# A change to a kernel

A Trainium2 kernel in raw Bass. Each change is traced through the code before it is run; then its result is given, and at the end why.

## The inputs

From the reference program:

~~~python
D_MODEL = 1024
BATCH = 1
SEQ = 512
DEPTH = 2
HEAD_DIM = 64
SB_HEADS = D_MODEL // HEAD_DIM
SW_Q_HEADS = D_MODEL // HEAD_DIM
SW_KV_HEADS = max(1, SW_Q_HEADS // 8)
SW_GROUP = SW_Q_HEADS // SW_KV_HEADS
SW_IN = (SW_Q_HEADS + 2 * SW_KV_HEADS) * HEAD_DIM
WINDOW = 128
BLOCK = 128
ROPE_THETA = 500000.0
ROT_DIM = HEAD_DIM // 4
D_FF = ((8 * D_MODEL // 3 + 255) // 256) * 256
N_MIXERS = 2
N_SB_LAYERS = (DEPTH + 1) // 2
N_SW_LAYERS = DEPTH // 2
EPS = 1e-6
GRID_W = 64
CTX_LEN = 256
A_HEADS = D_MODEL // (2 * HEAD_DIM)
A_WIDTH = A_HEADS * 2 * HEAD_DIM
A_IN_WIDTH = 4 * A_WIDTH
B_HEADS = D_MODEL // HEAD_DIM
B_KV_HEADS = 4
B_GROUP = B_HEADS // B_KV_HEADS
B_WIDTH = B_HEADS * HEAD_DIM
B_KV_WIDTH = B_KV_HEADS * HEAD_DIM
B_IN_WIDTH = 2 * B_WIDTH + 2 * B_KV_WIDTH
MIX_WIDTH = A_WIDTH
Q_BLOCK = 128
BAND = Q_BLOCK + 2 * WINDOW
ROPE_THETA_2 = 10000.0
NORM_EPS = 1e-6
SUBLN_EPS = 1e-5
NEG_INF = -1e30
ATTN_SCALE = HEAD_DIM ** -0.5
N_B_LAYERS = DEPTH // 2
def setup_inputs(seed=0):
    out = dict(first_inputs(seed))
    for name, value in second_inputs(seed + 1).items():
        if name != "x":
            out[name + "_2"] = value
    return out
def setup_inputs(seed=0):
    import zlib
    import numpy as np
    out = dict(_drawn_inputs(seed))
    spreads = {}
    factors = {'sw_q_gain': 8.0,
     'sw_k_gain': 8.0,
     'sw_sinks': 8.0,
     'b_mod_2': 5.761,
     'norm_g_2': 6.971,
     'a_lambda_q1_2': 7.677,
     'a_lambda_k1_2': 8.0,
     'a_subln_g_2': 8.0,
     'b_sink_2': 8.0,
     'final_g_2': 2.732}
    for name, (base, spread) in spreads.items():
        noise = np.random.default_rng([zlib.crc32(name.encode()), seed]).standard_normal(out[name].shape)
        drawn = base * np.exp(spread * noise) if base else spread * noise
        out[name] = __import__('jax').numpy.asarray(drawn.astype(out[name].dtype))
    for name, factor in factors.items():
        out[name] = (out[name] * factor).astype(out[name].dtype)
    return out
~~~

## The kernel

This version passes the check below. Parts that the changes do not touch are left out, as marked.

~~~python
from collections import namedtuple
from contextlib import ExitStack
import numpy as np
import concourse.bass as bass
from concourse import mybir
ALU = mybir.AluOpType
ACT = mybir.ActivationFunctionType
AX_X = mybir.AxisListType.X
F32 = mybir.dt.float32
F32R = mybir.dt.float32r
I32 = mybir.dt.int32
P = 128
D_MODEL = 1024
KT = D_MODEL // P
SEQ = 512
NBLK = SEQ // P
CTX = 256
KEYS = CTX + SEQ
HEAD = 64
# ... lines 20 to 23 left out
SCALE = HEAD ** -0.5
SLOTS = 4
MOD_RAWS = 3
MOD_LOADS = 12
RAWS = 2
START = 1
# ... lines 30 to 35 left out
LN_EXP = "natural_log_exp_and_others"
LAM_INIT = 0.2
F_IDENT, F_ROT_SW, F_ROT_AX, F_HEADMEAN, F_MEAN1024, F_MEAN128, F_DUP0, F_DUP1 = range(8)
R_IDENT, R_UPPER, R_ONES, R_SW_PREV, R_CAUSAL, R_B_PREV = range(6)
# ... lines 40 to 42 left out
def shape_constants():
    r = np.arange(P)
    row, col = r[:, None], r[None, :]
# ... lines 46 to 84 left out
class Stage:
    def __init__(self, kind, slot0, uses, layer=0, j=0, w=None, gated=False, ctx=False, gain=0,
                 who="x", mod=False):
        self.kind, self.slot0, self.uses = kind, slot0, uses
        self.layer, self.j, self.w, self.gated, self.ctx = layer, j, w, gated, ctx
        self.gain, self.who, self.mod = gain, who, mod
class Plan:
    def __init__(self):
        self.stages = []
# ... lines 94 to 96 left out
    def stage(self, kind, lead=0, fixed=0, times=0, count=(), **kw):
        st = Stage(kind, self.slot0, list(self.uses), **kw)
# ... lines 99 to 101 left out
        st.loop_slot0, st.loop_uses = self.slot0, list(self.uses)
# ... lines 103 to 105 left out
        st.before = dict(self.numbers)
        st.n = {name: self.numbers[name] for name in count}
        for name in count:
            self.numbers[name] += 1
        st.end_slot0, st.end_uses = self.slot0, list(self.uses)
        self.stages.append(st)
def half(st, t, it=0):
    slot = (st.slot0 + t) % SLOTS
    return slot, st.uses[slot] + t // SLOTS + it
def loop_half(st, t, it):
    slot = (st.loop_slot0 + t) % SLOTS
    return slot, st.loop_uses[slot] + it
def make_plan():
    plan = Plan()
    def norm(gain, **kw):
# ... lines 121 to 133 left out
    plan.stage("sw", lead=2, fixed=2, times=4)
    plan.stage("out", lead=8, w="sw", count=("res",))
    ffn(1, 1)
    norm(48, mod=True, layer=0)
    norm(48, mod=True, layer=0, who="c")
    plan.stage("diff", fixed=4, times=8)
    plan.stage("out", lead=8, w="o0", gated=True, layer=0, ctx=True, count=("res", "cres"))
    norm(56, mod=True, layer=1)
    norm(56, mod=True, layer=1, who="c")
    plan.stage("band", lead=4, fixed=2, times=8)
    plan.stage("out", lead=8, w="o1", gated=True, layer=1, count=("res",))
# ... lines 145 to 153 stand in the diff
    def more(st):
        return st is not last_out
    def tiled(w):
        return w.rearrange("(k p) n -> p k n", p=P)
    w_gate_up = [[tiled(a["ffn_w_gate_up"][l, j]) for j in range(2)] for l in range(2)]
    w_down = [[tiled(a["ffn_w_down"][l, j]) for j in range(2)] for l in range(2)]
    w_mod = [tiled(a["w_mod_2"][l]) for l in range(2)]
# ... lines 161 to 164 left out
    with ExitStack() as ctx:
        def sb(name, shape, dt=F32):
            return ctx.enter_context(nc.sbuf_tensor(name, shape, dt))
        def sem(name):
            return ctx.enter_context(nc.semaphore(name))
        x = sb("x", [P, KT, SEQ])
        xc = sb("xc", [P, KT, CTX])
        act_h, act_l = sb("act_h", [P, KT, SEQ], F32R), sb("act_l", [P, KT, SEQ], F32R)
        raw = sb("raw", [P, RAWS, 1024])
        wh, wl = sb("wh", [P, SLOTS, 1024], F32R), sb("wl", [P, SLOTS, 1024], F32R)
# ... lines 175 to 178 left out
        diag = sb("diag", [P, 2, P])
# ... lines 180 to 191 left out
        def scoped(*tensors):
            with ExitStack() as local:
                return [local.enter_context(nc.sbuf_tensor(n, s, d)) for n, s, d in tensors]
# ... lines 195 to 225 left out
        actc_h, actc_l = scoped(("actc_h", [P, KT, CTX], F32R), ("actc_l", [P, KT, CTX], F32R))
# ... lines 227 to 234 left out
        (yt, yrows) = scoped(("yt", [P, KT, SEQ], F32), ("yrows", [P, NBLK, D_MODEL], F32))
        ps = ctx.enter_context(nc.psum_tensor("ps", [P, 8, SEQ], F32))
        psf = ps[:, :, :].rearrange("p b f -> p (b f)")
# ... lines 238 to 246 left out
        def by(engine, names, prefix=""):
            got = [sem(prefix + name) for name in names.split()]
            counted[engine] += got
            return got[0] if len(got) == 1 else got
        def family(prefix, **names):
            return {name: by(engine, name, prefix + "_")
                    for engine, listed in names.items() for name in listed.split()}
        def start(engine, which):
            for semaphore in counted[which]:
                engine.nop().then_inc(semaphore, START)
        landed = [sem(f"landed{s}") for s in range(SLOTS)]
        hi_done = [by("act", f"hi_done{s}") for s in range(SLOTS)]
        lo_done = [by("dve", f"lo_done{s}") for s in range(SLOTS)]
        product = [by("pe", f"product{s}") for s in range(SLOTS)]
        ms_done = by("pe", "ms_done")
        ln_done, r_done, xhi_done = by("act", "ln_done r_done xhi_done")
# ... lines 263 to 269 stand in the diff
        setup_in, small, tables = sem("setup_in"), sem("small"), sem("tables")
        tr_done, consts_done, rows_zero = sem("tr_done"), sem("consts_done"), sem("rows_zero")
        sc_done = sem("sc_done")
        mod_landed = [sem(f"mod_landed{b}") for b in range(MOD_RAWS)]
        mod_used, mod_turned = by("pe", "mod_used mod_turned")
        mod_copied = by("act", "mod_copied")
        lam_sum, lam_exp = sem("lam_sum"), sem("lam_exp")
        trig, dve_link = sem("trig"), sem("dve_link")
        etr_done, rows_out, out_sem = sem("etr_done"), sem("rows_out"), sem("out_sem")
        B = record(**family("sb", pool="zero", pe="vtr z cum pv", act="qh kh vt vh e1 ln sph e2 wh oh",
                   dve="ql kl vl zout zc sp0 sp spl sub0 sub wl ol"))
# ... lines 281 to 293 left out
        def load(sp, src, slot, n, partner, own=0):
            sp.wait_ge(lo_done[slot], START + own)
            if partner is not None:
                sp.wait_ge(lo_done[partner[0]], START + partner[1])
            if not isinstance(n, int) and isinstance(partner[1], int):
                sp.wait_ge(lo_done[slot], START + n)
            dst = raw[:, slot % RAWS, :]
            if len(src.shape) == 3:
                dst = dst.rearrange("p (k n) -> p k n", k=src.shape[1])
            sp.dma_start(dst, src).then_inc(landed[slot], 16)
# ... lines 304 to 307 left out
        def split_lo(dve, slot, n):
            dve.wait_ge(hi_done[slot], START + n + 1)
            dve.tensor_tensor(wl[:, slot, :], raw[:, slot % RAWS, :], f32(wh[:, slot, :]),
                              ALU.subtract).then_inc(lo_done[slot], 1)
        def three_pass(pe, bank, w_lo, w_hi, r_lo, r_hi, start, stop, skip=False):
# ... lines 313 to 319 stand in the diff
                if norm is not None:
                    pe.wait_ge(xlo_done, START + 8 * norm + k + 1)
                last = three_pass(pe, bank, wtile(wl, slot, k), wtile(wh, slot, k), rl[:, k, :],
                                  rh[:, k, :], k == 0, k == KT - 1)
# ... lines 324 to 329 stand in the diff
                last.then_inc(product[slot], 1)
        def square(act, st, n, who="x"):
            up, sq, acc, src, w = ((xup_done, sq_done, acc_done, x, SEQ) if who == "x" else
                                   (cup_done, csq_done, cacc_done, xc, CTX))
            b = 8 * st.n["res" if who == "x" else "cres"] + n
            act.wait_ge(up, START + b + 1)
            if b >= 2:
# ... lines 337 to 354 stand in the diff
            return None if isinstance(n, int) and n < 0 else (slot, n + 1)
        def loop_partner(st, t, it, fixed):
            other = (t + 2) % SLOTS
            slot = (st.loop_slot0 + other) % SLOTS
# ... lines 359 to 363 left out
        def _(sp):
            for dst, src in (
# ... lines 366 to 372 left out
                sp.dma_start(dst, src).then_inc(setup_in, 16)
# ... lines 374 to 379 left out
            for st in stages:
                if st.kind == "mod":
                    for n in range(MOD_LOADS):
                        if n >= MOD_RAWS:
                            sp.wait_ge(mod_used, START + n - MOD_RAWS + 1)
# ... lines 385 to 407 left out
                elif st.kind == "sw":
                    for t in range(2):
                        ring_load(st, w_sw_in[:, :, bass.ds(D_MODEL + t * P, P)], t)
                    with sp.Fori(0, 4) as i:
                        for t in range(2):
                            loop_load(st, w_sw_in[:, :, bass.ds(i * 256 + t * P, P)], t, i, 2)
                elif st.kind == "diff":
                    with sp.Fori(0, 8) as i:
                        for t in range(4):
                            loop_load(st, w_a_in[:, :, bass.ds(i * P + t * D_MODEL, P)], t, i, 4)
                elif st.kind == "band":
                    for t in range(4):
                        ring_load(st, w_b_in[:, :, bass.ds(D_MODEL + 256 * (t % 2) + P * (t // 2), P)], t)
# ... lines 421 to 429 stand in the diff
            pool.wait_ge(rows_zero, 2)
            ng = a["norm_gains"].rearrange("l j (k n) -> (l j k) n", n=P)
            for dst, src in (
# ... lines 433 to 441 left out
                    (sinks[:, 0, :], a["sw_sinks"].to_broadcast([P, 16])),
                    (sinks[:, 1, :], a["b_sink_2"].to_broadcast([P, 16])),
                    (lam4[:, 0, :], a["a_lambda_q1_2"].to_broadcast([P, HEAD])),
                    (lam4[:, 1, :], a["a_lambda_k1_2"].to_broadcast([P, HEAD])),
                    (lam4[:, 2, :], a["a_lambda_q2_2"].to_broadcast([P, HEAD])),
# ... lines 447 to 460 stand in the diff
                        pool.memset(f32(t[:, :, :]), 0.0).then_inc(B.zero, 1)
                if st.kind in ("sw", "band"):
                    w, cfg = (W["sw"], sw) if st.kind == "sw" else (W["bw"], bw)
                    pool.wait_ge(xlo_done, START + 8 * st.before["norm"])
                    for t in (cfg.vz_h, cfg.vz_l):
                        pool.memset(f32(t[:, :, :]), 0.0).then_inc(w.zero, 1)
                if st.kind == "sw":
                    pool.dma_start(tmp[:, 4, :].bitcast(I32), a["positions"].to_broadcast([P, SEQ])).then_inc(tables, 16)
                if st.kind in ("diff", "band"):
                    if st.kind == "diff":
                        pool.wait_ge(xlo_done, START + 8 * st.before["norm"])
# ... lines 472 to 485 left out
        DIFF_BANKS = ((ps[:, 3, :], ps[:, 4, 0:CTX]), (ps[:, 5, :], ps[:, 6, CTX:]),
# ... lines 487 to 501 left out
        def _(pe):
            start(pe, "pe")
            def transposes(bank, src, n):
                for b in range(n):
                    last = pe.transpose(psf[:, bank * SEQ + b * P:bank * SEQ + (b + 1) * P],
                                        src(b), fconst(F_IDENT))
                return last
            def setup():
# ... lines 510 to 512 left out
                for k in range(KT):
                    pe.wait_ge(xup_done, START + k + 1)
                    transposes(k, lambda b: crows[:, b, k * P:(k + 1) * P], 2).then_inc(tr_done, 1)
                pe.wait_ge(small, 16 * 17)
                pe.wait_ge(cup_done, START + 2)
                transposes(0, lambda b: vrows[:, :], 1)
                transposes(1, lambda b: brows[:, :], 1).then_inc(tr_done, 1)
            def modulation(st):
                pe.wait_ge(sc_done, 2)
                pe.wait_ge(consts_done, 3)
                for n in range(MOD_LOADS):
# ... lines 524 to 526 left out
                    for k in range(KT):
                        last = pe.matmul(ps[0:2, 2 + n % 4, :], silu_rows[:, k, :], mod_raw[:, n % MOD_RAWS, k, :],
# ... lines 529 to 531 left out
                for c in range(48):
                    last = pe.transpose(psf[:, 2 * c:2 * c + 2], mod_rows[0:2, c * P:(c + 1) * P],
                                        kf[0:2, F_IDENT * P:F_IDENT * P + 2])
                last.then_inc(mod_turned, 1)
            def norm(st):
                who_c = st.who == "c"
# ... lines 538 to 544 left out
            def ffn(st):
# ... lines 546 to 554 left out
                def down(t, it, ks, first=False, final=False):
# ... lines 556 to 558 left out
                    for n in range(KT):
                        if first and n == 4:
                            pe.wait_ge(hf_done, START + FT * (f + 1))
                        for u in range(2):
                            last = three_pass(pe, ps[:, (4 + n) % 8, :], wtile(wl, slots[u][0], n),
# ... lines 564 to 577 left out
            def stick_breaking(st):
# ... lines 579 to 585 left out
                def scores(i, e):
# ... lines 587 to 591 left out
                    for j in range(NBLK):
                        last = three_pass(pe, psf[:, zoff[j]:zoff[j] + SEQ - j * P],
# ... lines 594 to 596 left out
                def running_sums(i, e):
                    pe.wait_ge(B.spl, START + i * 2 + e + 1)
                    for j in range(NBLK):
                        n = SEQ - j * P
                        for p, part in enumerate((sp_l, sp_h)):
                            last = pe.matmul(psf[:, coff[j]:coff[j] + n], kr[:, R_UPPER, :],
                                             part[:, zoff[j]:zoff[j] + n], start=p == 0, stop=j == NBLK - 1 and p == 1)
                            for j2 in range(j + 1, NBLK):
                                n2 = SEQ - j2 * P
                                last = pe.matmul(psf[:, coff[j] + n - n2:coff[j] + n], kr[:, R_ONES, :],
# ... lines 607 to 609 left out
                def attend(i, e):
                    pe.wait_ge(B.wl, START + i * 2 + e + 1)
# ... lines 612 to 614 left out
                    for j in range(NBLK):
                        n = SEQ - j * P
                        vz = [t[:, j, e * P:(e + 1) * P] for t in (sbvz_l, sbvz_h)]
                        last = three_pass(pe, ps[:, 5, j * P:], vz[0], vz[1], w_l[:, zoff[j]:zoff[j] + n],
                                          w_h[:, zoff[j]:zoff[j] + n], e == 0 and j == 0,
                                          e == 1 and j == NBLK - 1, skip=True)
                    last.then_inc(B.pv, 1)
# ... lines 622 to 661 left out
            def window(st, w, cfg, tiles_of, normed):
                m = st.before["norm"] - 1
                has_ctx = cfg.ctx_len > 0
                rot = F_ROT_SW if normed else F_ROT_AX
                tiles_n = cfg.keys // P
                for m2 in range(cfg.kvs // 2):
                    if m2:
                        pe.wait_ge(w.rp, m2 + w.base.rp)
# ... lines 670 to 679 stand in the diff
                    rope(w, m2, rot, 5, 6, normed)
                    pe.wait_ge(w.rp, m2 + 1 + w.base.rp)
                    if has_ctx:
                        pe.wait_ge(w.kc, m2 + 1 + w.base.kc)
                    for g in range(2):
                        last = pe.matmul(ps[:, g, :], fconst(F_DUP0 + g), tmp[:, 3, :], start=True, stop=True)
                        if has_ctx:
                            last = pe.matmul(ps[:, 2, g * CTX:(g + 1) * CTX], fconst(F_DUP0 + g),
                                             tmp[:, 1, 0:CTX], start=True, stop=True)
                        last.then_inc(w.dup, 1)
                    pe.wait_ge(w.vf, m2 + 1 + w.base.vf)
                    pe.wait_ge(w.kdc, 2 * m2 + 2 + w.base.kdc)
                    vf = cfg.pr[:, :, :].rearrange("p a b -> p (a b)")
                    transposes(2, lambda b: vf[:, b * P:(b + 1) * P], tiles_n).then_inc(w.vtr, 1)
                def scores(i, u, c, k):
# ... lines 695 to 702 left out
                    for col, tile, n in pieces(tiles):
                        here = [(q * P, mask) for q, (_, mask) in enumerate(tiles)
                                if mask is not None and col <= q * P < col + n * P]
                        dst = psf[:, region(k) + col:region(k) + col + n * P]
                        last = three_pass(pe, dst, cfg.q_l[r, j * P:(j + 1) * P],
# ... lines 708 to 710 left out
                        for q, (mcol, mask) in enumerate(here):
                            last = pe.matmul(psf[:, region(k) + mcol:region(k) + mcol + P],
                                             kr[:, R_IDENT, :], kr[:, mask, :], start=False,
                                             stop=q == len(here) - 1)
                    last.then_inc(w.sc, 1)
# ... lines 716 to 719 left out
                def values(c, k):
# ... lines 721 to 726 left out
                    for b, (tile, _) in enumerate(tiles):
                        v = slice(HEAD * (1 - e), HEAD * (1 - e) + P)
                        last = three_pass(pe, ps[:, 7, j * P:(j + 1) * P], cfg.vz_l[:, tile, v],
# ... lines 730 to 732 left out
                    last.then_inc(w.pvd, 1)
# ... lines 734 to 744 left out
                def chunk(i, u, more_queries):
# ... lines 746 to 751 left out
                    for k in range(STEPS):
# ... lines 753 to 757 left out
                        if more_queries:
# ... lines 759 to 764 left out
                            if k >= 6 and has_ctx:
                                gate(c2, range(4 * k - 24, 4 * k - 20))
                query(0, 0, 0)
                rope(w, cfg.kvs // 2, rot, 5, 6, normed)
                if has_ctx:
                    gate(0)
# ... lines 771 to 783 stand in the diff
                    if j == 0:
                        pe.wait_ge(w.ql, START + h + 1)
                        pe.wait_ge(w.kl, START + h + 1)
# ... lines 787 to 790 left out
                    for e, c0, c1 in (((0, 0, CTX), (1, 0, CTX)) if j < 2 else
                                      ((0, SEQ, KEYS), (0, 0, SEQ), (1, CTX, KEYS), (1, 0, CTX))):
                        r = slice(HEAD * e, HEAD * e + HEAD)
                        if j >= 2 and (e, c0) == (1, 0):
                            pe.wait_ge(w.first, START + h * 4 + (j - 1))
                        last = three_pass(pe, psf[:, KEYS * e + c0:KEYS * e + c1], aq_l[r, q], aq_h[r, q],
                                          ak_l[r, c0:c1], ak_h[r, c0:c1], True, True)
                        if j >= 2 and (e, c0) == (0, SEQ):
                            last.then_inc(w.first, 1)
                    last.then_inc(w.sc, 1)
# ... lines 801 to 803 left out
                def values(h, j):
# ... lines 805 to 810 left out
                    dst = ps[:, 6, j * P:(j + 1) * P] if j < 2 else ps[:, 7, (j - 2) * P:(j - 1) * P]
                    for b in range(nt):
                        t = slice(b * P, (b + 1) * P)
                        last = three_pass(pe, dst, av_l[:, t], av_h[:, t], apt_l[:, t], apt_h[:, t],
                                          b == 0, b == nt - 1)
                    last.then_inc(w.pvd, 1)
                def head(h, more_heads):
                    todo = [(t, k) for t in range(4) for k in range(KT)]
                    def gap(n):
                        if more_heads:
                            part, rest = todo[:n], todo[n:]
                            todo[:] = rest
                            for t in range(4):
                                ks = [k for t2, k in part if t2 == t]
# ... lines 825 to 837 left out
                            scores(h, j + 1)
                        values(h, j)
                    pe.wait_ge(w.osqc, START + h + 1)
# ... lines 841 to 848 stand in the diff
                unit(0, 2, range(KT))
                unit(0, 3, range(KT))
                with pe.Fori(0, 7) as h:
                    head(h, True)
                head(7, False)
            def out_projection(st):
                r = st.n["res"]
                oh, ol, ready, count = {"sb": (o_h, o_l, B.ol, 8), "sw": (sw.o_h, sw.o_l, W["sw"].ol, 8),
                                        "o0": (act_h, act_l, A.fl, 8 + 8), "o1": (bw.o_h, bw.o_l, W["bw"].ol, 8 + 8)}[st.w]
                pe.wait_ge(ready, START + count)
                with pe.Fori(0, 2) as i:
                    for t in range(4):
                        pe.wait_ge(xup_done, START + i * 4 + (8 * r + t - 3))
                        if st.ctx:
                            pe.wait_ge(cup_done, START + i * 4 + (8 * st.n["cres"] + t - 3))
                        project(pe, *half(st, t, i), ps[:, t, :], oh, ol,
                                ctx_args=(ps[:, 4 + t, 0:CTX], actc_h, actc_l) if st.ctx else None)
            def end():
                pe.wait_ge(xf_done, START + 8 * stages[-1].before["norm"])
# ... lines 868 to 893 left out
        def _(act):
            start(act, "act")
            def setup():
# ... lines 897 to 908 left out
                act.wait_ge(lam_sum, 2)
                act.activation(nlam[:, 0:2], nlam[:, 0:2], ACT.Exp).then_inc(lam_exp, 1)
            def norm(st):
# ... lines 912 to 917 stand in the diff
                act.activation(tmp[:, 5, 0:w], ps[:, 5 if who_c else 4, 0:w], ACT.Ln,
                               bias=eps_t[:, 0:1]).then_inc(ln_done, 1)
                act.wait_ge(ln_done, START + m + 1)
# ... lines 921 to 923 left out
                if st.next_kind == "ffn":
                    act.preload_act_table(ACT.Silu)
                dst = actc_h if who_c else act_h
                for k in range(KT):
                    act.wait_ge(xf_done, START + 8 * m + k + 1)
                    src = tmp[:, 2 + k % 2, 0:w]
# ... lines 930 to 933 left out
                    else:
                        act.activation(dst[:, k, :], src, ACT.Copy).then_inc(xhi_done, 1)
# ... lines 936 to 1052 left out
            def window(st, w, cfg, tiles_of, normed):
                has_ctx = cfg.ctx_len > 0
                which = 1 if has_ctx else 0
# ... lines 1056 to 1165 left out
            def differential(st):
                w = A
                def taken(h, t):
                    bank, ctx_bank = DIFF_BANKS[t]
                    slot, n = loop_half(st, t, h)
                    act.wait_ge(product[slot], START + n + 1)
                    if t < 2:
# ... lines 1173 to 1175 left out
                        act.activation(tmp[:, 0, :], bank, ACT.Copy).then_inc(w.qf, 1)
                    else:
                        act.wait_ge(w.vtr, START + h)
                        act.activation(av[:, 0:CTX], ctx_bank, ACT.Copy)
                        act.activation(av[:, CTX:KEYS], bank, ACT.Copy).then_inc(w.vf, 1)
# ... lines 1181 to 1188 left out
                def head(h, more_heads):
# ... lines 1190 to 1195 left out
                    act.activation(av_h[:, :], psf[:, 0:KEYS], ACT.Copy).then_inc(w.vh, 1)
# ... lines 1197 to 1201 left out
                    for j in range(DIFF_STEPS):
# ... lines 1203 to 1208 left out
                        act.activation(apt_h[:, 0:W], psf[:, 0:W], ACT.Copy).then_inc(w.pth, 1)
# ... lines 1210 to 1232 left out
                for k in range(KT):
                    act.wait_ge(w.ogc, START + 8)
                    act.activation(act_h[:, k, :], ao[:, k, :], ACT.Copy).then_inc(w.fh, 1)
                    act.activation(actc_h[:, k, :], oc[:, k, :], ACT.Copy).then_inc(w.fh, 1)
            def out_projection(st):
                for n in range(KT):
                    if n < 6 or more(st):
                        split_hi(act, *half(st, n + 2))
# ... lines 1241 to 1248 stand in the diff
                    act.activation(yrows[:, b, 0:SEQ], ps[:, 2 * b, :], ACT.Copy).then_inc(rows_out, 1)
            for st in stages:
                if st.kind == "setup":
                    setup()
                elif st.kind == "mod":
                    modulation(st)
                elif st.kind == "norm":
                    norm(st)
# ... lines 1257 to 1272 left out
        def _(dve):
# ... lines 1274 to 1279 left out
            def setup():
# ... lines 1281 to 1283 left out
                for col, value in enumerate((EPS, SUBLN_EPS, float(np.pi / 2), 1.0)):
                    last = dve.memset(eps_t[:, col:col + 1], value)
                last.then_inc(consts_done, 1)
                for k in range(KT):
                    dve.wait_ge(tr_done, k + 1)
                    dve.tensor_copy(x[:, k, :], ps[:, k, :]).then_inc(xup_done, 1)
                for k in range(KT):
                    dve.wait_ge(tr_done, KT + k + 1)
                    dve.tensor_copy(xc[:, k, :], ps[:, k, 0:CTX]).then_inc(cup_done, 1)
# ... lines 1293 to 1298 stand in the diff
                for t in range(2):
                    link(dve.tensor_tensor(lam4[:, 2 * t, :], lam4[:, 2 * t, :], lam4[:, 2 * t + 1, :], ALU.mult))
                    dve.tensor_reduce(nlam[:, t:t + 1], lam4[:, 2 * t, :], AX_X, ALU.add).then_inc(lam_sum, 1)
                dve.wait_ge(lam_exp, 1)
                link(dve.tensor_tensor(nlam[:, 2:3], nlam[:, 1:2], nlam[:, 0:1], ALU.subtract))
                link(dve.tensor_scalar(nlam[:, 3:4], nlam[:, 2:3], -LAM_INIT, None, ALU.add))
            def modulation(st):
# ... lines 1306 to 1308 left out
                src = ps[:, 0, 0:96].rearrange("p (n v) -> p n v", v=2)
                dst = mod[:, :, :, :].rearrange("p l n v -> p (l n) v")
# ... lines 1311 to 1316 left out
            def norm(st):
                who_c, final = st.who == "c", st.who == "final"
# ... lines 1319 to 1321 left out
                src, hi, lo = (xc, actc_h, actc_l) if who_c else (x, act_h, act_l)
                def scaled(k):
                    g = gmod[:, st.layer, v, k:k + 1] if st.mod else vec[:, st.gain + k:st.gain + k + 1]
                    dst = yt[:, k, :] if final else tmp[:, 2 + k % 2, 0:w]
                    dve.scalar_tensor_tensor(dst, src[:, k, :], g, tmp[:, 5, 0:w], ALU.mult,
                                             ALU.mult).then_inc(xf_done, 1)
                def low(k):
                    dve.wait_ge(xhi_done, START + 8 * m + k + 1)
                    if st.mod:
                        dve.scalar_tensor_tensor(lo[:, k, :], tmp[:, 2 + k % 2, 0:w],
                                                 mod[:, st.layer, k, v:v + 1], f32(hi[:, k, :]), ALU.add,
                                                 ALU.subtract).then_inc(xlo_done, 1)
                    else:
                        dve.tensor_tensor(lo[:, k, :], tmp[:, 2 + k % 2, 0:w], f32(hi[:, k, :]),
                                          ALU.subtract).then_inc(xlo_done, 1)
                dve.wait_ge(cacc_done, START + 8 * st.before["cres"])
                if m:
                    dve.wait_ge(xlo_done, START + 8 * m)
# ... lines 1340 to 1346 left out
                for k in range(KT):
                    low(k)
                    if k + 2 < KT:
                        dve.wait_ge(xlo_done, START + 8 * m + k + 1)
                        scaled(k + 2)
            def residual(st, n, bank, coef, slot=None, use=None, who="x"):
                dst, up, w = (x, xup_done, SEQ) if who == "x" else (xc, cup_done, CTX)
                if slot is not None:
                    dve.wait_ge(product[slot], START + use + 1)
                dve.scalar_tensor_tensor(dst[:, n, :], ps[:, bank, 0:w], coef, dst[:, n, :], ALU.mult,
                                         ALU.add).then_inc(up, 1)
            def ffn(st):
                f = st.n["ffn"]
                with dve.Fori(0, FT // 2) as i:
                    def gated(u):
# ... lines 1362 to 1365 left out
                        dve.tensor_tensor(tmp[:, 2 + u, :], tmp[:, u, :], ps[:, 2 * u + 1, :],
                                          ALU.mult).then_inc(hf_done, 1)
# ... lines 1368 to 1386 left out
                for n in range(KT):
                    if n < KT - 1:
                        dve.wait_ge(down_done, START + 7 * f + n + 1)
# ... lines 1390 to 1395 stand in the diff
                    dve.tensor_tensor(sbq_l[:, :], ps[:, 6, :], f32(sbq_h[:, :]), ALU.subtract).then_inc(B.ql, 1)
                def k_lo(i):
                    dve.wait_ge(B.kh, START + i + 1)
                    dve.tensor_tensor(sbk_l[:, :], ps[:, 7, :], f32(sbk_h[:, :]), ALU.subtract).then_inc(B.kl, 1)
                def v_lo(i):
                    dve.wait_ge(B.vh, START + i + 1)
                    dve.tensor_tensor(v_of_pair(sbvz_l), ps[:, 7, :].rearrange("p (b e n) -> p b e n", e=2, n=HEAD),
                                      f32(v_of_pair(sbvz_h)), ALU.subtract).then_inc(B.vl, 1)
# ... lines 1404 to 1417 stand in the diff
                    dve.wait_ge(B.ln, START + g + 1)
                    dve.tensor_tensor(spf[:, :], zb[:, :], eb[:, :], ALU.max).then_inc(B.sp0, 1)
                    diagonals(spf, 0, ALU.mult, B.sp0, g, B.sp)
                    dve.wait_ge(B.sph, START + g + 1)
                    dve.tensor_tensor(sp_l[:, :], spf[:, :], f32(sp_h[:, :]), ALU.subtract).then_inc(B.spl, 1)
                def exponent(i, e):
                    g = i * 2 + e
                    dve.wait_ge(B.cum, START + g + 1)
                    dve.tensor_tensor(eb[:, 0:1024], zb[:, 0:1024], psf[:, 1536:2560], ALU.subtract)
                    dve.tensor_tensor(eb[:, 1024:1280], zb[:, 1024:1280], psf[:, 1280:1536],
                                      ALU.subtract).then_inc(B.sub0, 1)
                    diagonals(eb, 1, ALU.min, B.sub0, g, B.sub)
                def weights(i, e):
                    dve.wait_ge(B.wh, START + i * 2 + e + 1)
                    dve.tensor_tensor(w_l[:, :], eb[:, :], f32(w_h[:, :]), ALU.subtract).then_inc(B.wl, 1)
# ... lines 1433 to 1463 left out
            def rope_scale(w, job, gain):
                dve.wait_ge(w.rr, job + 1 + w.base.rr)
                dve.scalar_tensor_tensor(tmp[:, 0, :], tmp[:, 0, :], gain, tmp[:, 2, :], ALU.mult,
                                         ALU.mult).then_inc(w.qn, 1)
            def rope(w, job, rot_bank, split=None, dst=tmp[:, 3, :]):
# ... lines 1469 to 1471 left out
                dve.tensor_tensor(tmp[:, 3, :], ps[:, rot_bank, :], tmp[:, 5, :], ALU.mult).then_inc(w.t2, 1)
                dve.tensor_tensor(tmp[:, 0, :], tmp[:, 0, :], tmp[:, 4, :], ALU.mult).then_inc(w.rc, 1)
                dve.wait_ge(w.t2, job + 1 + w.base.t2)
                dve.wait_ge(w.rc, job + 1 + w.base.rc)
                dve.tensor_tensor(dst, tmp[:, 3, :], tmp[:, 0, :], ALU.add).then_inc(w.rp, 1)
# ... lines 1477 to 1487 left out
            def window(st, w, cfg, tiles_of, normed):
                has_ctx = cfg.ctx_len > 0
                which = 1 if has_ctx else 0
# ... lines 1491 to 1609 left out
            def differential(st):
# ... lines 1611 to 1621 left out
                def combine(h, j):
# ... lines 1623 to 1627 left out
                    dve.tensor_scalar(st_nm[:, 1, 2:3], st_nm[:, 0, 3:4], nlam[:, 3:4], None,
                                      ALU.mult).then_inc(w.rc1, 1)
                    dve.wait_ge(w.rc1, START + n)
                    dve.tensor_scalar(apr[:, 1, 0:W], apr[:, 1, 0:W], st_nm[:, 1, 2:3], None,
                                      ALU.mult).then_inc(w.pn0, 1)
                    dve.wait_ge(w.pn0, START + n)
                    dve.scalar_tensor_tensor(apr[:, 0, 0:W], apr[:, 0, 0:W], st_nm[:, 0, 2:3],
                                             apr[:, 1, 0:W], ALU.mult, ALU.add).then_inc(w.pn, 1)
                def head(h, more_heads):
# ... lines 1637 to 1641 left out
                    dve.tensor_tensor(av_l[:, :], psf[:, 0:KEYS], f32(av_h[:, :]), ALU.subtract).then_inc(w.vl, 1)
# ... lines 1643 to 1659 left out
                    dve.scalar_tensor_tensor(tmp[:, 3, :], ps[:, 7, :], gain_a[:, 0:1], tmp[:, 0, :], ALU.mult,
                                             ALU.mult).then_inc(w.on, 1)
                    dve.wait_ge(w.orc, START + h + 1)
                    dve.scalar_tensor_tensor(tmp[:, 1, CTX:2 * CTX], ps[:, 6, 0:CTX], gain_a[:, 0:1],
                                             tmp[:, 1, 0:CTX], ALU.mult, ALU.mult).then_inc(w.onc, 1)
# ... lines 1665 to 1667 left out
                    dve.tensor_tensor(oc[:, h, :], tmp[:, 1, CTX:2 * CTX], ag[:, 0:CTX], ALU.mult).then_inc(w.ogc, 1)
# ... lines 1669 to 1678 left out
                for k in range(KT):
                    dve.wait_ge(w.fh, START + 2 * k + 1)
                    dve.tensor_tensor(act_l[:, k, :], ao[:, k, :], f32(act_h[:, k, :]),
                                      ALU.subtract).then_inc(w.fl, 1)
                    dve.wait_ge(w.fh, START + 2 * k + 2)
                    dve.tensor_tensor(actc_l[:, k, :], oc[:, k, :], f32(actc_h[:, k, :]),
                                      ALU.subtract).then_inc(w.fl, 1)
            def out_projection(st):
# ... lines 1687 to 1695 stand in the diff
                    dve.tensor_copy(yrows[:, b, SEQ:], ps[:, 2 * b + 1, :]).then_inc(rows_out, 1)
            for st in stages:
                if st.kind == "setup":
                    setup()
                elif st.kind == "mod":
                    modulation(st)
                elif st.kind == "norm":
                    norm(st)
# ... lines 1704 to 1730 left out
    y = nc.dram_tensor("y_out", (1, SEQ, D_MODEL), F32, kind="ExternalOutput").ap()
# ... lines 1732 to 1734 left out
~~~

## The check

Each version is built for the chip and then run in the instruction-level simulator with its race detector on. The run must end, and the outputs must be finite and agree with the reference within bounds. A version can fail by a data race, a semaphore race, a deadlock, NaN or inf, wrong values, a read of memory that it has not written, or a refusal by the build. The simulator fills memory that was never written with NaN and refuses most reads of bytes that still belong to an earlier tile. The race detector takes semaphore waits and drains, with what follows from them, as order. Queue order serves between TensorE's matmuls and transposes, except in the row-tile case below; on another engine it does not order a compute instruction's write after an earlier compute instruction's read, whatever the distance. It also counts as data races, when nothing orders them, two engines on one PSUM bank and 32-partition quadrant, reads included; two matmuls from different row tiles of one tiling mode into one bank and quadrant; and two Pool instructions in which different Q7 cores both read or both write the same 16 partitions, the cores being counted from each operand's start partition. A wait on an engine's compute instruction covers its earlier compute instructions. Most reads of SBUF or PSUM bytes last written under another tensor's name are refused, padding included.

## Change 1, to the kernel above

~~~diff
--- before.py
+++ after.py
@@ -145,9 +145,9 @@
     norm(64, who="final")
     plan.stage("end")
     return plan
-def build_program(nc, a, y_out):
+def build_program(nc, a, y_out, debug_after=None, debug_out=None):
     plan = make_plan()
-    stages = plan.stages
+    stages = plan.stages if debug_after is None else plan.stages[:debug_after]
     for st, following in zip(plan.stages, plan.stages[1:] + [None]):
         st.next_kind = following.kind if following else None
     last_out = [st for st in plan.stages if st.kind == "out"][-1]
@@ -263,7 +263,7 @@
         xf_done, xlo_done = by("dve", "xf_done xlo_done")
         xup_done, cup_done = by("dve", "xup_done cup_done")
         sq_done, csq_done = by("act", "sq_done csq_done")
-        acc_done, cacc_done = by("pool", "acc_done cacc_done")
+        acc_done, cacc_done = by("dve", "acc_done cacc_done")
         sil_done, hhi_done = by("act", "sil_done hhi_done")
         hf_done, hlo_done = by("dve", "hf_done hlo_done")
         down_done = by("pe", "down_done")
@@ -313,7 +313,7 @@
             pe.matmul(bank, w_lo, r_hi, start=start, stop=False, skip_group_check=skip)
             pe.matmul(bank, w_hi, r_lo, start=False, stop=False, skip_group_check=skip)
             return pe.matmul(bank, w_hi, r_hi, start=False, stop=stop, skip_group_check=skip)
-        def project(pe, slot, n, bank, rh, rl, norm=None, ctx_args=None, ks=range(KT)):
+        def project(pe, slot, n, bank, rh, rl, norm=None, ctx_args=None, ks=range(KT), ctx_norm=None):
             if 0 in ks:
                 pe.wait_ge(lo_done[slot], START + n + 1)
             for k in ks:
@@ -324,6 +324,8 @@
             if ctx_args is not None:
                 cbank, ch, cl = ctx_args
                 for k in ks:
+                    if ctx_norm is not None:
+                        pe.wait_ge(xlo_done, START + 8 * ctx_norm + k + 1)
                     last = three_pass(pe, cbank, wtile(wl, slot, k), wtile(wh, slot, k), cl[:, k, :],
                                       ch[:, k, :], k == 0, k == KT - 1)
             if KT - 1 in ks:
@@ -337,18 +339,18 @@
                 act.wait_ge(acc, START + b - 1)
             act.activation(tmp[:, (0 if who == "x" else 2) + n % 2, 0:w], src[:, n, :],
                            ACT.Square).then_inc(sq, 1)
-        def add_square(pool, st, n, who="x"):
+        def add_square(dve, st, n, who="x"):
             sq, acc, w = (sq_done, acc_done, SEQ) if who == "x" else (csq_done, cacc_done, CTX)
             dst = tmp[:, 4, :] if who == "x" else ssq_c[:, :]
             b = 8 * st.n["res" if who == "x" else "cres"] + n
-            pool.wait_ge(sq, START + b + 1)
+            dve.wait_ge(sq, START + b + 1)
             if n:
-                pool.wait_ge(acc, START + b)
+                dve.wait_ge(acc, START + b)
             src = tmp[:, (0 if who == "x" else 2) + n % 2, 0:w]
             if n == 0:
-                pool.tensor_copy(dst, src).then_inc(acc, 1)
+                dve.tensor_copy(dst, src).then_inc(acc, 1)
             else:
-                pool.tensor_tensor(dst, dst, src, ALU.add).then_inc(acc, 1)
+                dve.tensor_tensor(dst, dst, src, ALU.add).then_inc(acc, 1)
         block = ctx.enter_context(nc.Block())
         def ring_partner(st, t, it=0):
             slot, n = half(st, t - 2, it)
@@ -421,9 +423,22 @@
                     with sp.Fori(0, 8) as i:
                         for t in range(2):
                             loop_load(st, w_b_in[:, :, bass.ds(i * P + t * 1536, P)], t, i, 2)
-            sp.wait_ge(rows_out, 8)
-            sp.dma_start(y_out[0].rearrange("(b p) d -> p b d", p=P), yrows[:, :, :]).then_inc(out_sem, 16)
-            sp.wait_ge(out_sem, 16)
+            if debug_out is not None:
+                last = stages[-1]
+                for t in range(2):
+                    s = (last.end_slot0 + t) % SLOTS
+                    load(sp, w_mod[0][:, :, t * P:(t + 1) * P], s, last.end_uses[s], (((s + 2) % SLOTS), last.end_uses[(s + 2) % SLOTS]), own=last.end_uses[s])
+                res = sum("res" in s.n for s in stages)
+                cres = sum("cres" in s.n for s in stages)
+                sp.wait_ge(xup_done, START + 8 * res)
+                sp.wait_ge(cup_done, START + 8 * cres)
+                sp.dma_start(debug_out[:, :, 0:SEQ], x[:, :, :]).then_inc(out_sem, 16)
+                sp.dma_start(debug_out[:, :, SEQ:], xc[:, :, :]).then_inc(out_sem, 16)
+                sp.wait_ge(out_sem, 32)
+            if stages[-1].kind == "end":
+                sp.wait_ge(rows_out, 8)
+                sp.dma_start(y_out[0].rearrange("(b p) d -> p b d", p=P), yrows[:, :, :]).then_inc(out_sem, 16)
+                sp.wait_ge(out_sem, 16)
         @block.gpsimd
         def _(pool):
             start(pool, "pool")
@@ -447,14 +462,6 @@
                     (lam4[:, 3, :], a["a_lambda_k2_2"].to_broadcast([P, HEAD]))):
                 pool.dma_start(dst, src).then_inc(small, 16)
             for st in stages:
-                if "res" in st.n:
-                    for n in range(KT):
-                        add_square(pool, st, n)
-                        if st.kind == "out" and st.ctx:
-                            add_square(pool, st, n, "c")
-                if st.kind == "setup":
-                    for n in range(KT):
-                        add_square(pool, st, n, "c")
                 if st.kind == "norm" and st.next_kind == "sb":
                     pool.wait_ge(acc_done, START + 8 * st.before["res"])
                     for t in (sbvz_h, sbvz_l):
@@ -670,10 +677,9 @@
                         pe.wait_ge(w.kdc, 2 * m2 + w.base.kdc)
                         pe.wait_ge(w.vtok, m2 + w.base.vtok)
                     slot, n = half(st, 2 * m2)
-                    if has_ctx and m2 == 0:
-                        pe.wait_ge(xlo_done, START + 8 * st.before["norm"])
-                    project(pe, slot, n, ps[:, 6, :], act_h, act_l, norm=m if not has_ctx else None,
-                            ctx_args=(ps[:, 7, 0:CTX], actc_h, actc_l) if has_ctx else None)
+                    project(pe, slot, n, ps[:, 6, :], act_h, act_l, norm=m - 1 if has_ctx else m,
+                            ctx_args=(ps[:, 7, 0:CTX], actc_h, actc_l) if has_ctx else None,
+                            ctx_norm=m if has_ctx else None)
                     slot, n = half(st, 2 * m2 + 1)
                     project(pe, slot, n, ps[:, 4, :], act_h, act_l,
                             ctx_args=(ps[:, 5, 0:CTX], actc_h, actc_l) if has_ctx else None)
@@ -771,13 +777,15 @@
                 run_chunks(pe, chunk)
             def differential(st):
                 w = A
-                def unit(h, t, ks):
+                def unit(h, t, ks, begun=True):
                     if 0 in ks:
                         pe.wait_ge(*((w.vf, START + h), (w.gsc, START + h), (w.rp, START + 2 * h + 1),
                                      (w.rp, START + 2 * h + 2))[t])
                     bank, ctx_bank = DIFF_BANKS[t]
+                    m = st.before["norm"] - 1
                     project(pe, *loop_half(st, t, h), bank, act_h, act_l,
-                            ctx_args=(ctx_bank, actc_h, actc_l), ks=ks)
+                            ctx_args=(ctx_bank, actc_h, actc_l), ks=ks,
+                            norm=None if begun else m - 1, ctx_norm=None if begun else m)
                 def rotate(h, t):
                     rope_rotate(w, 2 * h + t, F_ROT_AX, (3, 5)[t], False)
                 def scores(h, j):
@@ -841,8 +849,7 @@
                     pe.matmul(ps[:, 0, :], fconst(F_MEAN128), tmp[:, 0, :], start=True, stop=True)
                     pe.matmul(ps[:, 1, 0:CTX], fconst(F_MEAN128), tmp[:, 1, 0:CTX], start=True,
                               stop=True).then_inc(w.oms, 1)
-                pe.wait_ge(xlo_done, START + 8 * st.before["norm"])
-                unit(0, 0, range(KT))
+                unit(0, 0, range(KT), begun=False)
                 unit(0, 1, range(KT))
                 rotate(0, 0)
                 rotate(0, 1)
@@ -912,6 +919,8 @@
                 who_c, final = st.who == "c", st.who == "final"
                 w = CTX if who_c else SEQ
                 m = st.n["norm"]
+                if not who_c:
+                    act.preload_act_table_set(LN_EXP)
                 act.wait_ge(ms_done, START + m + 1)
                 if m:
                     act.wait_ge(xf_done, START + 8 * m)
@@ -1241,8 +1250,6 @@
                     square(act, st, n)
                     if st.ctx:
                         square(act, st, n, "c")
-                if st.next_kind == "norm":
-                    act.preload_act_table_set(LN_EXP)
             def end():
                 for b in range(NBLK):
                     act.wait_ge(etr_done, 2 * b + 1)
@@ -1293,6 +1300,9 @@
                 dve.wait_ge(tr_done, 2 * KT + 1)
                 link(dve.tensor_copy(vec[:, :], ps[:, 0, 0:92]))
                 dve.tensor_copy(b_mod[:, :], ps[:, 1, 0:48]).then_inc(consts_done, 1)
+                for who in ("x", "c"):
+                    for n in range(KT):
+                        add_square(dve, st, n, who)
                 dve.wait_ge(consts_done, 3)
                 link(dve.tensor_scalar(gain_a[:, :], vec[:, 88:89], 1.0 - LAM_INIT, None, ALU.mult))
                 link(dve.tensor_scalar(nsinks[:, :, :], sinks[:, :, :], -1.0, None, ALU.mult))
@@ -1390,6 +1400,9 @@
                         residual(st, n, (4 + n) % 8, 0.5)
                     else:
                         residual(st, n, (4 + n) % 8, 0.5, *half(st, 2 * FT + 21))
+                    if n:
+                        add_square(dve, st, n - 1)
+                add_square(dve, st, KT - 1)
             def stick_breaking(st):
                 def q_lo(i):
                     dve.wait_ge(B.qh, START + i + 1)
@@ -1404,14 +1417,15 @@
                 def clipped(i, e):
                     g = i * 2 + e
                     dve.wait_ge(B.z, START + g + 1)
+                    dve.wait_ge(B.wl, START + g)
+                    dve.tensor_scalar(eb[:, :], psf[:, 0:1280], SCALE, 30.0, ALU.mult, ALU.min).then_inc(B.zc, 1)
                     dve.tensor_scalar(zb[:, :], psf[:, 0:1280], SCALE, None, ALU.mult).then_inc(B.zout, 1)
-                    dve.wait_ge(B.zout, START + g + 1)
-                    dve.wait_ge(B.wl, START + g)
-                    dve.tensor_scalar(eb[:, :], zb[:, :], 30.0, None, ALU.min).then_inc(B.zc, 1)
                 def diagonals(t, which, op, before, g, done):
                     dve.wait_ge(before, START + g + 1)
-                    for j, col in enumerate((0, 512, 1024, 896)):
-                        last = dve.tensor_tensor(t[:, col:col + P], t[:, col:col + P], diag[:, which, :], op)
+                    first = t[:, 0:2 * SEQ].rearrange("p (a b) -> p a b", b=SEQ)[:, :, 0:P]
+                    second = t[:, 896:1152].rearrange("p (a b) -> p a b", b=P)
+                    for part in (first, second):
+                        last = dve.tensor_tensor(part, part, diag[:, which:which + 1, :].to_broadcast([P, 2, P]), op)
                     last.then_inc(done, 1)
                 def softplus(i, e):
                     g = i * 2 + e
@@ -1687,9 +1701,16 @@
                 for n in range(KT):
                     if n < 6 or more(st):
                         split_lo(dve, *half(st, n + 2))
+                    if n:
+                        add_square(dve, st, n - 1)
+                        if st.ctx:
+                            add_square(dve, st, n - 1, "c")
                     residual(st, n, n % 4, mod[:, st.layer, 16 + n, 0:1] if st.gated else 1.0, *half(st, n))
                     if st.ctx:
                         residual(st, n, 4 + n % 4, mod[:, st.layer, 16 + n, 1:2], who="c")
+                add_square(dve, st, KT - 1)
+                if st.ctx:
+                    add_square(dve, st, KT - 1, "c")
             def end():
                 for b in range(NBLK):
                     dve.wait_ge(etr_done, 2 * b + 2)
~~~

### Trace

1. Hunks in order.
 - `build_program` gains `debug_after` and `debug_out`, both None by default.
 - `acc_done` and `cacc_done` move from the pool list to the dve list.
 - `project` gains `ctx_norm`, a wait on `xlo_done` per k.
 - `add_square` takes `dve`; it touches tmp rows 0 to 4 and `ssq_c`.
 - SP: a debug block, and the final store under `kind == "end"`.
 - Pool: the add_square block is removed.
 - PE `window`: the whole wait on norm c is replaced by per-k waits. PE `differential`: the same in `unit(0, 0)`; banks 3 and 4.
 - ACT: the `LN_EXP` preload moves from `out_projection` into `norm`.
 - DVE: add_square in setup, ffn and out_projection.
 - `clipped`: `eb` is now written from PSUM before `zb`. `diagonals`: four ops become two.

2. Debug arguments. With both None, `stages` is `plan.stages`, the debug block is skipped, and the last stage is `plan.stage("end")`, so `rows_out` 8 and the store remain. Closed.

3. Start counts. Does each moved semaphore still get its START? `start(engine, which)` adds 1 for each name in `counted[which]`. Other dve names such as `xlo_done` are already awaited as START plus a count, so the dve list is started. All increments of both semaphores now come from DVE. Closed.

4. Out projection, deadlock. DVE trip n: `split_lo(n + 2)`, add n-1, residual n. ACT trip n: `split_hi(n + 2)`, square n.
 - Trip 0: residual 0 raises `xup_done`; square 0 needs it.
 - Trip 1: DVE's split_lo(3) needs split_hi(3), which on ACT follows square 0, which needs residual 0, already issued. Add 0 needs square 0. Residual 1 follows.
 - Trip 5: square 5 waits acc START+8r+4, that is adds 0 to 3; add 3 stands in DVE trip 4. Closed.
 - Trip 7: add 6, residual 7, then add 7 after the loop; square 7 needs add 5, from trip 6.
 The c squares follow the x squares in both queues. No cycle.

5. ffn. DVE trip n: residual n, then add n-1. Square n-1 needs residual n-1 and add n-3, both earlier. The last add follows the loop. No cycle in the printed lines; the ACT ffn body is left out.

6. Setup. DVE runs 8 x adds, then 8 c adds, the order the pool had. They stand after the `b_mod` copy raises `consts_done` and before the lambda work, whose ACT consumer `act.wait_ge(lam_sum, 2)` prints last before its Exp. The earlier ACT setup lines are left out. The transposes DVE waits for need `xup_done`, `cup_done` and `small`, none of which waits on an add. Closed on what is printed.

7. add_square memory order. Add n reads its own sum after `dve.wait_ge(acc, START + b)`, which orders the read after the write. Does the copy at n = 0 overwrite tmp row 4 while an older DVE reader (`rope`) is unordered? It waits for sq, and ACT's square waited for `xup_done`, a later DVE increment that covers the older DVE reads. ACT reuse of rows 0 to 3 waits for acc START+b-1, so add b-2 has read. `norm` waits on `cacc_done` before writing rows 2 and 3. The operands are full-partition fp32 SBUF. Closed.

8. Pool without its adds. The memset of `sbvz` still waits for `acc_done`; the position DMA into tmp row 4 follows an `xlo_done` wait, which lies after PE's mean over that row. Closed.

9. Per-k waits in band. With m the c norm, norm m-1 is x. The x pass waits START+8(m-1)+k+1 and writes bank 6; the c pass waits START+8m+k+1 and writes bank 7. The c norm's mean sits in bank 5. The second project writes banks 4 and 5, after k = 7 of norm c, when ACT's Ln has read bank 5. Residual reads of banks 6 and 7 precede norm x on DVE. Closed.

10. Differential. `unit(0, 0, begun=False)` writes bank 3, then bank 4 columns 0 to 255 once norm c has k = 0. Bank 4 held norm x's mean, read before any xlo of norm x. `unit(0, 1)` takes bank 5 after all of norm c. The `unit` waits at h = 0 are START counts. Closed.

11. Preload. `norm` on x loads `LN_EXP` before its Ln; the c norm follows with the same set. Closed.

12. `diagonals`. First view: columns 0:128 and 512:640. Second view: 896:1024 and 1024:1152. These are the old four blocks; `diag` is repeated over two by a zero step. The increment on the later op covers the earlier one. Closed.

13. `clipped`, values and PSUM. `eb` = min(SCALE·z, 30), the same value as before. The bank release `B.zout` is now on the later of two PSUM reads, so it covers both. The write of `eb` follows `B.wl` START+g, so the previous pair's reader is done. `zb`'s old readers in `exponent` raised `sub0`, awaited in `diagonals`. Those close.

14. `zb` read after write. Question: what orders `softplus`'s read of `zb` after the write? The writer is now last: `dve.tensor_scalar(zb[:, :], psf[:, 0:1280], ...).then_inc(B.zout, 1)`. The reader is `dve.tensor_tensor(spf[:, :], zb[:, :], eb[:, :], ALU.max)`, behind only `dve.wait_ge(B.ln, START + g + 1)`.
 - Before the change `dve.wait_ge(B.zout, START + g + 1)` stood inside `clipped`, and zc came after zout, so the chain through ACT also covered `zb`.
 - Now, at g = 0: `eb` raises zc to START+1, and ACT can run e1 and ln on `eb`, raising ln to START+1. A wait on zc covers the `eb` op and earlier ones, while the `zb` op comes after it. The removed wait was the printed order.
 - The Trainium skill's VectorE page says the drain does not make a same-engine read-after-write safe and that a semaphore is needed; it also reports that one intervening op removed the stale read on silicon. The check takes waits and drains as order, and between one engine's compute instructions grants queue order only to TensorE's matmuls and transposes, except in the row-tile case.
 - The ACT lines for e1 and ln, and the DVE caller between `clipped` and `softplus`, are left out. An ACT wait on zout there would close the gap, but the printed dataflow gives ACT only `eb` to read in that span.
 Later reads of `zb` in `exponent` follow cum, which follows spl, a DVE increment after the write. Only the max is exposed, at every g.

15. Weighing. The moved adds, the per-k waits and the merged diagonals hold. The one open access is `softplus` reading `zb`, which lost its wait and whose remaining chain starts one instruction too early. It is met in the first stick-breaking pair. The data should usually arrive in time, so values would look right while the order is missing. The forecast is a data race on `zb`, less than certain because of the omitted lines.

Verdict before the run: it fails with a data race (chance of passing: 36 in 100).

### Result

The version failed with a data race.

~~~text
RaceCondition: Single-core race (core 0)
READ(zb) without proper synchronization with prior op WRITE(zb) which is DVE instruction #222, but this READ is only synchronized with DVE instructions through #221.
Prior Instruction I-9983 : DVE TensorScalarPtr out=[dt.float32@zb_set:[[1280, 128], [1, 1280]]] in=[dt.float32@ps_set:[[4096, 128], [1, 1280]], 0.125] op0=AluOpType.mult reverse0=False op1=AluOpType.bypass reverse1=False apply_transpose=False is_tensor_scalar_addr=False is_scalar_tensor_tensor=False is_tensor_tensor_scan=False negate_second_output=False  update:S[sb_zout]++1
Current Instruction I-9985 : DVE TensorTensor wait:S[sb_ln]>=R[DVE_tmp_9976] out=[dt.float32@spf_set:[[1280, 128], [1, 1280]]] in=[dt.float32@zb_set:[[1280, 128], [1, 1280]], dt.float32@eb_set:[[1280, 128], [1, 1280]]] op=AluOpType.max  update:S[sb_sp0]++1
~~~

## Trying a fix

Step 14 found this fault. The message's WRITE(zb), DVE instruction #222, is the `B.zout` op in `clipped`; the READ is `softplus`'s max, whose `B.ln` wait covers DVE only through #221. A repair needs a `B.zout` wait before that read; placing it there keeps `eb` first.

~~~diff
--- before.py
+++ after.py
@@ -1431,4 +1431,5 @@
                     g = i * 2 + e
                     dve.wait_ge(B.ln, START + g + 1)
+                    dve.wait_ge(B.zout, START + g + 1)
                     dve.tensor_tensor(spf[:, :], zb[:, :], eb[:, :], ALU.max).then_inc(B.sp0, 1)
                     diagonals(spf, 0, ALU.mult, B.sp0, g, B.sp)
~~~

The wait counts the `zb` write of the same g, because `B.zout` rises once per pair from START. That write stands earlier in the DVE queue and does not depend on the wait, so no deadlock arises. Later `zb` reads in `exponent` follow the same wait. No space is added. The remaining risk is a fault in the later stages, which the first run may not have reached: moved adds, per-k waits or left-out lines. Chance of passing: 83 in 100.

The patched version passed the check.

The run confirms that the wait before the max closes the race and that nothing later in the check fails, though the patched version was not run on a chip. It cures the fault and keeps `eb` first; only the deleted wait returns, at the reader. The end of `clipped` would serve too. The try's "A repair needs a `B.zout` wait" is too strict, since the check also takes a drain between the two operations as order. Its "once per pair" holds for a pair of `i` and `e`: with `g = i * 2 + e`, `B.zout` rises once for each `g`, twice for each `i`.

## Why change 1 failed

Between a VectorE write and a later VectorE read of the same bytes, the check takes as order only a drain, or a wait whose chain starts from a semaphore that the write, or a later VectorE compute instruction, raises. The Trainium skill's VectorE page says that the pipeline flush after each operation does not make such a read safe. Before the change, `zb` was written first and awaited, and `B.zc` came after it. The page also reports that one intervening operation removed the stale read; whether a chip would read stale bytes here is unclear.

The trace in hindsight. Step 14 decided the case, and its open doubt is settled: no wait on zout in the left-out e1 and ln lines ordered this read. One sentence of step 10 is too wide: the `unit` waits at h = 0 are bare START counts for t = 0 and t = 1, while t = 2 and t = 3 wait for `w.rp` at START + 1 and START + 2. That does not touch the verdict.

Steps 5, 6 and 8 rest partly on left-out ACT, PE and Pool lines; the patched version keeps the moved adds and passes, so the check accepts them. Step 15's "The data should usually arrive in time" is a guess that no run tested.

To carry over. When two producers on one engine's queue are reordered and a wait is dropped, check for each later reader which producer's increment its remaining semaphore chain starts from. A chain from the earlier one does not cover the later one.
